# A change to a kernel

A Trainium2 kernel in raw Bass. Each change is traced through the code before it is run; then its result is given, and at the end why.

## The inputs

From the reference program:

~~~python
D_MODEL = 2048
BATCH = 1
SEQ = 512
DEPTH = 1
DEC_BATCH = 8
DEC_SEQ = 4
PAST_LEN = 4096
PAGE_SIZE = 128
N_META = 16
H_A = 4
DH_A = 128
D_A = H_A * DH_A
H_IDX = 16
D_IDX = 64
TOPK_MAX = 256
N_BUCKETS = 32
MAX_DIST = 128
Q_BLOCK = 128
H_B = 12
P_B = 64
D_B = H_B * P_B
N_B = 128
G_B = 2
CONV_W = 4
CONV_B = D_B + 2 * G_B * N_B
H_C = 6
DK_C = 128
DV_C = 128
D_C = H_C * DV_C
CONV_C = 2 * H_C * DK_C + H_C * DV_C
D_MIX = D_A + D_B + D_C
D_FF = 4 * D_MODEL
CHUNK = 64
EPS = 1e-6
ATTN_SCALE = DH_A ** -0.5
IDX_SCALE = (H_IDX * D_IDX) ** -0.5
SPLIT_SIZES = (D_A, D_A, D_A, H_IDX * D_IDX, D_IDX, H_IDX, D_B, CONV_B, H_B, CONV_C, D_C, H_C, H_C)
N_IN = sum(SPLIT_SIZES)
kernel_name = "hybrid_dsa_ssd_gdn_decode_step"
~~~

The reference program's inputs, by name, type and shape:

~~~text
x_prompt: float32 [1, 512, 2048]
x_sample: float32 [8, 4, 2048]
cache_k: float32 [1, 320, 128, 4, 128]
cache_v: float32 [1, 320, 128, 4, 128]
cache_kidx: float32 [1, 320, 128, 64]
page_table: int32 [8, 32]
state_ssm_conv: float32 [1, 8, 3, 1280]
state_ssm: float32 [1, 8, 12, 64, 128]
state_gdn_conv: float32 [1, 8, 3, 2304]
state_gdn: float32 [1, 8, 6, 128, 128]
meta_tokens: float32 [16, 2048]
rel_bias: float32 [32, 4]
norm_mix: float32 [1, 2048]
w_in: float32 [1, 2048, 7784]
q_norm: float32 [1, 128]
k_norm: float32 [1, 128]
ssm_conv_w: float32 [1, 4, 1280]
ssm_conv_b: float32 [1, 1280]
ssm_dt_bias: float32 [1, 12]
ssm_A_log: float32 [1, 12]
ssm_D: float32 [1, 12]
ssm_norm: float32 [1, 768]
gdn_conv_w: float32 [1, 4, 2304]
gdn_dt_bias: float32 [1, 6]
gdn_A_log: float32 [1, 6]
gdn_norm: float32 [1, 128]
w_out: float32 [1, 2048, 2048]
norm_mlp: float32 [1, 2048]
w_up: float32 [1, 2048, 8192]
w_down: float32 [1, 8192, 2048]
~~~

## The kernel

This version passes the check below. Parts that the changes do not touch are left out, as marked.

~~~python
from collections import namedtuple
from contextlib import ExitStack
import numpy as np
import concourse.bass as bass
from concourse import mybir
F32 = mybir.dt.float32
U32 = mybir.dt.uint32
I32 = mybir.dt.int32
ALU = mybir.AluOpType
ACT = mybir.ActivationFunctionType
AX = mybir.AxisListType
AP = bass.AP
P = 128
# ... lines 14 to 17 left out
DB, DT = 8, 4
# ... lines 19 to 21 left out
NT = [128, 128, 128, 128, TOK - 512]
TAIL = NT[4]
TAILP = TP - 512
HA, DH = 4, 128
DA = HA * DH
HI, DI = 16, 64
HB, PB, NB = 12, 64, 128
DBm = HB * PB
HC, DK = 6, 128
DC = HC * DK
# ... lines 32 to 34 left out
PAST, PAGE, PAGES = 4096, 128, 32
# ... lines 36 to 44 left out
N_Q, N_K, N_V, N_KI, N_WI, N_ZB, N_DT, N_ZC, N_A, N_B = 0, 512, 1024, 1536, 1600, 1616, 2384, 2396, 3164, 3170
NTM = 3176
# ... lines 47 to 68 left out
    for kind, segs, row in plan:
# ... lines 70 to 101 left out
    onehot = (t5_bucket_np(m)[None, :] == np.arange(32)[:, None]).astype(f)
# ... lines 103 to 124 left out
class LoadAndNorm:
    def __init__(self, nc, dram, sb):
        self.nc, self.dram, self.sb = nc, dram, sb
    def enter(self, ctx, stage, ps):
        sem = lambda n: ctx.enter_context(self.nc.semaphore(f"ln_{n}"))
        sbuf = lambda n, s: ctx.enter_context(self.nc.sbuf_tensor(f"ln_{n}", s, F32))
        self.xT, self.first3, self.tile = sbuf("xT", [P, KT, TOK]), sbuf("x_tok", [P, 3, D]), sbuf("tile", [P, 4, TOK])
        self.ss, self.rstd = sbuf("ss", [P, 5]), sbuf("rstd", [P, TOK])
# ... lines 133 to 141 left out
        flat = (self.stage if i == 3 else self.tile)[:, :, :].rearrange("p a b -> p (a b)")
# ... lines 143 to 157 left out
        ident = self.sb["ident"]
# ... lines 159 to 179 left out
    def squares(self, act):
        h, sb = self.sb["h"], self.sb
        for i in range(5):
            n = NT[i]
            act.wait_ge(self.x_in[i], 16 * len(tile_rows(i)))
            junk = h[0:n, i // 4, :, :].rearrange("p k t -> p (k t)")[:, D * (i % 4):D * (i % 4 + 1)]
            act.activation(junk.bitcast(F32R), self.x_tok(i)[0:n, :], ACT.Square, accum_out=self.ss[0:n, i:i + 1]
                           ).then_inc(self.squared, 1)
        act.wait_ge(self.squared, 5)
        for rows, cols in ((slice(0, P), slice(0, 4)), (slice(0, TAIL), slice(4, 5))):
            act.activation(self.ss[rows, cols], self.ss[rows, cols], ACT.Sqrt, bias=sb["eps"][rows, 0:1], scale=1.0 / D
                           ).then_inc(self.root, 1)
# ... lines 192 to 206 left out
        for rows, cols in ((slice(0, P), slice(0, 4)), (slice(0, TAIL), slice(4, 5))):
# ... lines 208 to 229 left out
def project_in(nc, dram, sb, plan, tag, banks, side=None, front=None):
# ... lines 231 to 233 left out
    with ExitStack() as ctx:
        sem = lambda n: ctx.enter_context(nc.semaphore(f"{tag}_{n}"))
        stage = ctx.enter_context(nc.sbuf_tensor(f"{tag}_stage", [P, 4, CH], F32))
        ps = [ctx.enter_context(nc.psum_tensor(f"{tag}_ps{n}", [P, CH], F32)) for n in range(banks)]
# ... lines 238 to 336 left out
        def _(act):
# ... lines 338 to 354 left out
            for n, ld in enumerate(loads):
                for x in range(outputs(ld)):
# ... lines 357 to 360 left out
                    else:
                        rows, cols = slice(0 if x < 4 else 64, P), ld.width
# ... lines 363 to 421 left out
class Chain:
    def __init__(self, eng, sem):
        self.eng, self.sem, self.n = eng, sem, 0
# ... lines 425 to 429 left out
T_X, T_B, T_GQ, T_GK, T_GV = 0, 6 * P, 8 * P, 14 * P, 20 * P
TM_COLS = 26 * P
RAW = 3 + TOK
XW = RAW + DB * 7
YW = XW - 3
def convolve(nc, dram, sb):
    with ExitStack() as ctx:
        sem = lambda n: ctx.enter_context(nc.semaphore(n))
        sbuf = lambda n, s: ctx.enter_context(nc.sbuf_tensor(n, s, F32))
        R = 4
# ... lines 440 to 448 left out
        par_in, zeroed = sem("conv_par_in"), sem("conv_zeroed")
        x_in = [sem(f"conv_x_in{n}") for n in range(R)]
        laid, first, conv, act_ready, turned = sem("laid"), sem("first_tap"), sem("conv_done"), sem("silu_ready"), sem("turned")
# ... lines 452 to 455 left out
        before = lambda f: sum(g < f for g in turned_f)
# ... lines 457 to 475 left out
        def _(pool):
# ... lines 477 to 481 left out
            for f in range(NCONV):
                x, own = xp[:, f % R], xp[:, f % R, RAW:XW].rearrange("p (b c) -> p b c", c=7)
# ... lines 484 to 493 left out
        def _(act):
            def silu(f):
                if F_B <= f < F_Q:
                    pass
                elif f >= R:
                    act.wait_ge(turned, before(f - R + 1))
                act.wait_ge(conv, f + 1)
                act.activation(dest(f)[:, 0:TP], y[:, f % 2, 0:TP], ACT.Silu)
                own = y[:, f % 2, RAW:RAW + DB * 7 - 3]
                src = AP(tensor=own.tensor, offset=own.offset, ap=[list(own.ap[0]), [7, DB], [1, DT]])
                act.activation(dest(f)[:, TP:TOK].rearrange("p (b t) -> p b t", t=DT), src, ACT.Silu
                               ).then_inc(act_ready, 1)
# ... lines 506 to 548 left out
        def _(pe):
            ident = sb["ident"]
# ... lines 551 to 567 left out
def bc(ap, shape):
    return ap.broadcast_to(shape)
def gates(nc, dram, consts, sb):
    with ExitStack() as ctx:
        sem = lambda n: ctx.enter_context(nc.semaphore(n))
        sbuf = lambda n, s: ctx.enter_context(nc.sbuf_tensor(n, s, F32))
# ... lines 574 to 577 left out
        squares, rn = sbuf("g_squares", [P, 2 * HC, P]), sb["rn"]
        ps = ctx.enter_context(nc.psum_tensor("g_ps", [P, 5, 36], F32))
        pe_ps = ctx.enter_context(nc.psum_tensor("g_el", [P, 13, 18], F32))
        par_in, cleared, raw_in, chain, exp_u, ln_w, exp_b, rate_ready, g_ready, sums, cums, done = (
            sem(f"g_{n}") for n in ("par_in", "cleared", "raw_in", "chain", "exp_u", "ln_w", "exp_b", "rate_ready",
                                    "g_ready", "sums", "cums", "done"))
        za, wr, sq_ready, summed, root = (sem(f"g_{n}") for n in ("za", "wr", "sq_ready", "summed", "root"))
# ... lines 585 to 587 left out
        def _(sp):
# ... lines 589 to 596 left out
            for i in range(5):
                rows = slice(P * i, P * i + NT[i])
# ... lines 599 to 698 left out
def scans(nc, dram, consts, sb):
    with ExitStack() as ctx:
        sem = lambda n: ctx.enter_context(nc.semaphore(f"sc_{n}"))
        sbuf = lambda n, s: ctx.enter_context(nc.sbuf_tensor(f"sc_{n}", s, F32))
        psum = lambda n: ctx.enter_context(nc.psum_tensor(f"sc_{n}", [P, 4, P], F32))
        tm, bcT, ys, yg, sT, st = (sb[n] for n in ("tm", "bcT", "y_ssd", "y_gdn", "sT", "st"))
        e_ps, a_ps, c_ps = [psum(f"e{n}") for n in range(4)], [psum(f"a{n}") for n in range(2)], [psum(f"c{n}") for n in range(2)]
        flat = lambda ps: ps[:, :, :].rearrange("p a b -> p (a b)")
# ... lines 707 to 740 left out
        def _(pe):
            ident = sb["ident"]
# ... lines 743 to 953 left out
        def _(dve):
# ... lines 955 to 1030 left out
            def inverses():
                yield
                for i in range(5):
                    n, m = NT[i], P * (i == 4)
                    qk = tm[0:n, i, T_GQ:T_GV].rearrange("p (h e) -> p h e", h=12)
# ... lines 1036 to 1099 left out
def scans_tail(nc, dram, sb):
    with ExitStack() as ctx:
        sem = lambda n: ctx.enter_context(nc.semaphore(f"tl_{n}"))
        sbuf = lambda n, s: ctx.enter_context(nc.sbuf_tensor(f"tl_{n}", s, F32))
        psum = lambda n: ctx.enter_context(nc.psum_tensor(f"tl_{n}", [P, 4, P], F32))
        tm, bcT, ys, yg, sT, st = (sb[n] for n in ("tm", "bcT", "y_ssd", "y_gdn", "sT", "st"))
        kbq, atT, ttT = sb["kbq_tail"], sb["atT_tail"], sb["ttT_tail"]
        e_ps, a_ps, c_ps = [psum(f"e{n}") for n in range(4)], [psum(f"a{n}") for n in range(2)], [psum(f"c{n}") for n in range(2)]
        flat = lambda ps: ps[:, :, :].rearrange("p a b -> p (a b)")
# ... lines 1109 to 1113 left out
        s_nat, s_smp = sb["s_nat"], used(0).rearrange("p (b c) -> p b c", b=DB)
# ... lines 1115 to 1128 left out
        parts = ((0, slice(0, 4)), (1, slice(4, 6)))
        nat = lambda ap: ap.rearrange("(q r) p n -> (r p) q n", r=2)
        block = ctx.enter_context(nc.Block())
        @block.sync
        def _(sp):
            for b in range(DB):
# ... lines 1135 to 1140 stand in the diff
            sp.dma_start(nat(dram["ssm_prompt"][0, 0]), s_out[:, :, :]).then_inc(saved, 16)
            sp.wait_ge(d["upd_out"], 12)
            for b in range(DB):
                sp.dma_start(dram["gdn_sample"][0, b].rearrange("h k v -> k h v"), st_smp[:, b]).then_inc(saved, 16)
            sp.wait_ge(s["upd_out"], 12)
            for b in range(DB):
                sp.dma_start(nat(dram["ssm_sample"][0, b]), s_nat[:, b]).then_inc(saved, 16)
        @block.gpsimd
        def _(pool):
# ... lines 1150 to 1154 left out
            for k in range(2):
                own = c_own[:, k, 1, TAILP:TAILP + DT]
                pool.tensor_copy(c_own[:, k, 0, 0:TAILP], bcT[:, 2 + k, 512:TP])
                pool.tensor_copy(AP(tensor=own.tensor, offset=own.offset, ap=[list(own.ap[0]), [TAIL + DT, DB], [1, DT]]),
                                 bcT[:, 2 + k, TP:TOK].rearrange("p (b t) -> p b t", b=DB)).then_inc(s["c_ready"], 1)
# ... lines 1160 to 1165 left out
            pool.tensor_tensor(h3(xdtw[0:n, :], HB), h3(xdt[:, :], HB),
                               bc(sb["wend"][0:n, 4, 0:12].unsqueeze(2), [n, HB, PB]), ALU.mult).then_inc(s["x_ready"], 1)
# ... lines 1168 to 1170 left out
            for z in range(2):
                part = slice(PB * z, PB * (z + 1))
                src = sb["el"][part, 5:13, 0:12].rearrange("p b (q r) -> p q b r", r=2)[:, :, :, z]
                pool.tensor_copy(el_nat[part, :, :], src).then_inc(s["el_ready"], 1)
# ... lines 1175 to 1183 left out
        def _(pe):
            ident = sb["ident"]
# ... lines 1186 to 1312 left out
        def _(dve):
# ... lines 1314 to 1368 left out
            def delta():
# ... lines 1370 to 1399 left out
                for x in range(12):
                    h, half = divmod(x, 2)
                    now = st_smp[:, 4 * half:4 * half + 4, h, :]
                    decay = sb["el"][:, 5 + 4 * half:9 + 4 * half, 12 + h:13 + h]
                    d_step(dve.tensor_tensor(now, now, bc(decay, [P, 4, P]), ALU.mult))
                    dve.wait_ge(d["upd"], x + 1)
# ... lines 1406 to 1455 stand in the diff
                    if i or k:
                        act.wait_ge(s["sq_b"], 2 * i + k)
                    if i and k == 0:
                        act.wait_ge(s["ss_c"], i)
                    act.activation(sq[0:n, 0:384], yb[0:n, i, 384 * k:384 * (k + 1)], ACT.Square,
# ... lines 1461 to 1537 stand in the diff
TM = TOK - META
UW = KB * P
HM = (TOK - META) // 2
def kept_half(h):
    return slice(h * HM, (h + 1) * HM)
def in_time(*streams):
    due = [next(stream, None) for stream in streams]
    while any(at is not None for at in due):
        who = min((at, n) for n, at in enumerate(due) if at is not None)[1]
# ... lines 1547 to 1557 left out
def attend_and_project(nc, dram, consts, sb):
    with ExitStack() as ctx:
        sem = lambda n: ctx.enter_context(nc.semaphore(f"ao_{n}"))
        sbuf = lambda n, s: ctx.enter_context(nc.sbuf_tensor(f"ao_{n}", s, F32))
# ... lines 1562 to 1566 left out
        mix = sb["mix"]
# ... lines 1568 to 1588 left out
        rows, keys = [P, P, P, P, TAILP], [P * (i + 1) for i in range(4)] + [TP]
# ... lines 1590 to 1601 left out
        for step in order:
# ... lines 1603 to 1630 left out
        def _(sp):
            new = dram["projN"]
            flat = lambda name: (dram[name].rearrange("a b t h d -> (a b t) (h d)") if len(dram[name].shape) == 5
# ... lines 1634 to 1655 left out
            def late_inputs():
# ... lines 1657 to 1661 left out
                skew = dram["skew"]
                for h in range(HA):
                    src = AP(tensor=skew.tensor, offset=skew[h].offset + 127, ap=[[767, P], [1, 640]])
# ... lines 1665 to 1867 left out
        def _(dve):
# ... lines 1869 to 1879 left out
            def sums():
                for n in range(UNITS):
                    yield unit_at(n + 1) + 3.0
                    dve.wait_ge(x_in[n % 4], 16 * (n // 4 + 1))
                    for half in range(2):
                        dst = xin[:, n % 4, kept_half(half)]
                        dve.wait_ge(s["product"], 2 * n + half + 1)
                        dve.tensor_tensor(dst, dst, w_ps[2 * (n % 2) + half][:, 0:HM], ALU.add).then_inc(s["added"], 1)
# ... lines 1888 to 2009 left out
SEG = PAST // 2
RING = 8
WINS = 8
# ... lines 2013 to 2019 stand in the diff
def sample_constants():
    r = np.arange(NROW)
    tok, h = r // HA, r % HA
    b, t = tok // DT, tok % DT
    own = (h[:, None, None] == np.arange(HA)[None, :, None]) & (b[:, None, None] == np.arange(TS)[None, None, :] // DT)
    rows = np.concatenate([(np.arange(P) % 32)[:, None], (PAST + t)[:, None], h[:, None] == np.arange(HA),
                           b[:, None] == np.arange(DB), own.reshape(NROW, NROW)], axis=1)
# ... lines 2027 to 2032 left out
def sample_scores(nc, dram, consts, sb):
    with ExitStack() as ctx:
        sem = lambda n: ctx.enter_context(nc.semaphore(f"ss_{n}"))
        sbuf = lambda n, s, t=F32: ctx.enter_context(nc.sbuf_tensor(f"ss_{n}", s, t))
# ... lines 2037 to 2054 left out
        def _(sp):
            for q in range(4):
                sp.dma_start(pt_i[32 * q:32 * (q + 1), :], dram["pages_q"][q].partition_broadcast(32)
                             ).then_inc(s["par_in"], 16)
            sp.dma_start(sb["c_rows"][:, :], consts["c_rows"]).then_inc(s["par_in"], 16)
            sp.dma_start(sb["c_toks"][:, :], consts["c_toks"]).then_inc(s["par_in"], 16)
            for x in range(2):
                src = dram["projT"][0:HI * DI, TP:TOK].rearrange("(h d) t -> d h t", d=DI)
                sp.dma_start(qs[64 * x:64 * (x + 1), :, :], src).then_inc(s["q_in"], 16)
# ... lines 2064 to 2193 left out
def sample_inputs(nc, dram, sb):
    with ExitStack() as ctx:
        sem = lambda n: ctx.enter_context(nc.semaphore(f"si_{n}"))
        sbuf = lambda n, s: ctx.enter_context(nc.sbuf_tensor(f"si_{n}", s, F32))
        gains, sq, ss = sbuf("gains", [TS, 2, DH]), sbuf("sq", [TS, 8, DH]), sbuf("ss", [TS, 8])
        ps = ctx.enter_context(nc.psum_tensor("si_ps", [P, 8, TS], F32))
# ... lines 2200 to 2226 left out
        def _(dve):
# ... lines 2228 to 2231 left out
            dve.tensor_reduce(ss[:, :], sq[:, :, :], AX.X, ALU.add).then_inc(s["summed"], 1)
            dve.wait_ge(s["root"], 1)
# ... lines 2234 to 2239 left out
            last.then_inc(s["normed"], 1)
            dve.wait_ge(s["turned"], 1)
# ... lines 2242 to 2244 left out
        def _(pe):
            pe.wait_ge(s["normed"], 1)
            for x in range(8):
                last = pe.transpose(ps[:, x, :], qkv[:, DH * x:DH * (x + 1)], sb["ident"][0:TS, 0:TS])
            last.then_inc(s["turned"], 1)
class Choose:
    dve_lows = 1000
    def __init__(self, nc, sb):
        self.nc, self.sb = nc, sb
    def enter(self, ctx):
        self.chain = ctx.enter_context(self.nc.semaphore("cf_chain"))
    def vector(self, dve):
        step = Chain(dve, self.chain)
# ... lines 2258 to 2268 left out
    def tensor(self, pe, place):
        pass
    def scalar(self, act, place):
        pass
    def gpsimd(self, pool):
        return iter(())
    def pool_steps(self, n):
# ... lines 2276 to 2283 stand in the diff
        psum = lambda n: ctx.enter_context(nc.psum_tensor(f"as_{n}", [P, 512], F32))
        self.pos, self.dead, self.phys, self.hit, self.capped = (
            sbuf(n, [TS, w]) for n, w in (("pos", NSEL), ("dead", NSEL), ("phys", TOPS), ("hit", TOPS), ("capped", TOPS)))
# ... lines 2287 to 2289 left out
        self.rows, self.qb, self.prod = sbuf("rows", [P, RING, DA]), sbuf("qb", [P, 4, DA]), sbuf("prod", [P, 2, DA])
        self.lt, self.own, self.p_t = sbuf("lt", [P, 2, NROW]), sbuf("own", [P, NROW]), sbuf("p_t", [P, 2, NROW])
# ... lines 2292 to 2294 left out
        self.o, self.oT = sbuf("o", [P, DH]), sbuf("oT", [P, HA, TS])
        more = sbuf("more", [P, 2 * DA])
        halves = self.qb[:, :, :].rearrange("p (y x) d -> p y (x d)", y=2)
# ... lines 2298 to 2303 stand in the diff
        self.n_ps, self.t_ps = small[:, 128:256], small[:, 256:384]
        self.rep_ps, self.pT_ps = pos_bank[:, 0:NSEL], pos_bank[:, 0:3 * NROW].rearrange("p (x r) -> p x r", x=3)
        self.dead_ps, self.l_ps = dead_bank[:, 0:NSEL], dead_bank[:, 0:2 * NROW]
        self.turned_ps = [dead_bank, pos_bank, small[:, 384:512]]
# ... lines 2308 to 2314 stand in the diff
        self.units = [(j, x) for j in range(TS) for x in range(2)]
        self.N = len(self.units)
    def gathers_by(self, n):
# ... lines 2318 to 2345 left out
    def sync(self, sp, n):
        queued = lambda n: min(TS, (self.gathers_by(n - 1) + 1) // 2)
        for j in range(queued(n - 1), queued(n)):
            if j >= 4:
                sp.wait_ge(self.s["multiplied"], 2 * (j - 3))
            sp.dma_start(self.qb[:, j % 4, :], self.dram["q_rows"][j].partition_broadcast(P)).then_inc(self.q_in[j % 4], 16)
        if n == FIRST_TILE:
            for x, name in enumerate(("q_norm", "k_norm")):
                sp.dma_start(self.gains[:, x, :], self.dram[name][0].partition_broadcast(P)).then_inc(self.s["gains_in"], 16)
        i = n - FIRST_TILE - 5
        if 0 <= i < 5:
# ... lines 2357 to 2365 stand in the diff
            if i < 3:
# ... lines 2367 to 2376 stand in the diff
        n = NT[i]
        qk3 = self.qk[i % 3][0:n, :].rearrange("p (h e) -> p h e", h=8)
        dve.wait_ge(self.s["root"], i + 1)
        step(dve.reciprocal(self.ss[0:n, :], self.ss[0:n, :]))
        step(dve.tensor_tensor(qk3, qk3, bc(self.ss[0:n, :].unsqueeze(2), [n, 8, DH]), ALU.mult))
# ... lines 2382 to 2384 left out
        last.then_inc(self.s["normed"], 1)
    def vector(self, dve):
        s, N, sb = self.s, self.N, self.sb
        pos, dead, phys, hit, capped, jump = self.pos, self.dead, self.phys, self.hit, self.capped, self.jump
        bias, near, dist, drop, p, o, prod = self.bias, self.near, self.dist, self.drop, self.p, self.o, self.prod
        col = lambda at, n=1: sb["c_rows"][:, at:at + n]
        step = Chain(dve, s["chain"])
# ... lines 2392 to 2449 left out
        own = self.own[:, :]
# ... lines 2451 to 2460 left out
        dve.tensor_tensor(self.pn[:, :, :], bc(p[:, TOPS:].unsqueeze(1), [P, DB, DT]),
                          bc(col(R_BATCH, DB).unsqueeze(2), [P, DB, DT]), ALU.mult).then_inc(s["p_ready"], 1)
# ... lines 2463 to 2466 left out
        for i in range(6):
            yield SHARE
            if i == 0:
                dve.wait_ge(s["gains_in"], 32)
# ... lines 2471 to 2473 left out
            if i < 5:
                dve.wait_ge(s["sq_ready"], i + 1)
                dve.tensor_reduce(self.ss[0:NT[i], :], self.sq[0:NT[i], :, :], AX.X, ALU.add).then_inc(s["summed"], 1)
# ... lines 2477 to 2479 left out
        for h in range(1, HA):
            ins = dve.scalar_tensor_tensor(out=o[:, :], in0=self.o_ps[:, DH * h:DH * (h + 1)], scalar=col(R_HEAD + h),
                                           in1=o[:, :], op0=ALU.mult, op1=ALU.add)
            if h < HA - 1:
                step(ins)
            else:
# ... lines 2486 to 2493 stand in the diff
        s = self.s
        if place == AT_SOFTMAX:
            act.wait_ge(s["mx_ready"], 1)
            act.activation(self.p[:, :], self.p[:, :], ACT.Exp, bias=self.mx[:, 0:1], accum_out=self.den[:, 0:1]
                           ).then_inc(s["exp_ready"], 1)
        i = (place - 2 * FIRST_TILE) // 2
        if place % 2 == 0 and 1 <= i <= 5:
            act.wait_ge(s["summed"], i)
            act.activation(self.ss[0:NT[i - 1], :], self.ss[0:NT[i - 1], :], ACT.Sqrt, bias=self.sb["eps"][0:NT[i - 1], 0:1],
                           scale=1.0 / DH).then_inc(s["root"], 1)
        if place % 2 == 0 and 0 <= i < 5:
            act.wait_ge(self.qk_in[i % 3], 48 * (i // 3 + 1))
            act.activation(self.sq[0:NT[i], :, :], self.qk[i % 3][0:NT[i], :].rearrange("p (h e) -> p h e", h=8), ACT.Square
                           ).then_inc(s["sq_ready"], 1)
# ... lines 2508 to 2516 left out
        i = (place - 2 * FIRST_TILE - 5) // 2
        if place % 2 == 1 and 0 <= i < 5:
            n = NT[i]
            act.wait_ge(s["qk_turned"], i + 1)
            if i:
                act.wait_ge(s["att_saved"], 16 * i)
            for x in range(2):
                act.activation(self.turn_out[:, 4 * x:4 * x + 4, 0:n],
                               self.turned_ps[x].rearrange("p (h t) -> p h t", h=HA)[:, :, 0:n], ACT.Copy)
            act.activation(self.turn_out[:, 8, 0:n], self.turned_ps[2][:, 0:n], ACT.Copy).then_inc(s["turn_copied"], 1)
# ... lines 2527 to 2532 stand in the diff
            pe.wait_ge(s["pos_ready"], 1)
            rep = sb["c_toks"][rows_of(0), T_REP:T_REP + NROW]
            pe.matmul(self.rep_ps, rep, self.pos[:, :], start=True, stop=True)
            pe.matmul(self.dead_ps, rep, self.dead[:, :], start=True, stop=True).then_inc(s["spread"], 1)
        if place == AT_PLACES:
# ... lines 2538 to 2565 left out
        if place % 2 == 1 and 0 <= i < 5:
            n = NT[i]
            pe.wait_ge(s["normed"], i + 1)
            pe.wait_ge(s["pT_ready"], 1)
            if i:
                pe.wait_ge(s["turn_copied"], i)
            for x in range(2):
                for h in range(HA):
                    pe.transpose(self.turned_ps[x][:, P * h:P * h + n], self.qk[i % 3][0:n, DA * x + DH * h:DA * x + DH * (h + 1)],
# ... lines 2575 to 2580 stand in the diff
BANKS = 8
GROUPS, GT = 8, FF // 8 // P
PER = GT * P // 128
KEPT = [128, 128, 128, 128, TS]
KA = DA // P
WIDE = CHUNK_W // KA
NCH = D // WIDE
def output_and_mlp(nc, dram, sb):
    with ExitStack() as ctx:
        sem = lambda n: ctx.enter_context(nc.semaphore(f"om_{n}"))
        sbuf = lambda n, s: ctx.enter_context(nc.sbuf_tensor(f"om_{n}", s, F32))
        x, h, hid = sbuf("x", [P, KT, TM]), sbuf("h", [P, 2, KT, TM]), sbuf("hid", [P, 2, GT, TM])
        ring, raw, relu = sbuf("ring", [P, 2, 2, CHUNK_W]), sbuf("raw", [P, PARTS, CHUNK_W // PARTS]), sbuf("relu", [P, 4, HM])
        ps = [ctx.enter_context(nc.psum_tensor(f"om_ps{n}", [P, CH], F32)) for n in range(BANKS)]
# ... lines 2595 to 2599 left out
        masked, h_hi, lo_even, lo_odd, sq_ready, summed, rstd_ready, gained, scaled, masked_r = (
            sem(n) for n in ("masked", "h_hi", "lo_even", "lo_odd", "sq_ready", "summed", "rstd_ready", "gained",
# ... lines 2602 to 2607 left out
        mix = hid[:, :, :, :].rearrange("p a k t -> p (a k) t")
        place = lambda n: KT - KA + n if n < KA else n - KA
# ... lines 2610 to 2627 left out
        def _(sp):
            def load(n, part_of):
                for q in range(PARTS):
                    if not (isinstance(n, int) and n == 0):
                        sp.wait_ge(split[q], n)
                    src = part_of(q)
# ... lines 2634 to 2854 left out
        def _(act):
            def tile_high(n):
                act.wait_ge(masked, n + 1)
                act.activation(f32r(h[:, 0, place(n), :]), tile[:, 2 + n % 2, :], ACT.Copy).then_inc(h_hi, 1)
            for k in range(KA):
                tile_high(k)
            for k in range(KT):
                for half in range(2):
                    act.wait_ge(evac[2 * (k % 3) + half], k // 3 + 1)
                if k >= 2:
                    act.wait_ge(summed, k - 1)
                act.activation(square_tile(k), x[:, k, :], ACT.Square).then_inc(sq_ready, 1)
# ... lines 2867 to 2881 left out
            for i in range(5):
                act.wait_ge(tm_out, 4 * i + 4)
                yp, ys, rows = dram["y_prompt"][0], dram["y_sample"].rearrange("b t d -> (b t) d"), y_tok(i)
                if i < 4:
                    act.dma_start(yp[P * i:P * (i + 1), :], rows).then_inc(y_out[i], 16)
                else:
                    act.dma_start(ys, rows[0:TS, :]).then_inc(y_out[i], 16)
            for i in range(5):
                act.wait_ge(y_out[i], 16)
def build(nc, dram, consts):
    with ExitStack() as ctx:
        sbuf = lambda n, s, t=F32: ctx.enter_context(nc.sbuf_tensor(n, s, t))
        sb = {}
        for name, cols in (("ident", P), ("ones", P), ("eps", 1)):
# ... lines 2896 to 2901 stand in the diff
        with nc.Block() as block:
            @block.sync
            def _(sp):
                sp.dma_start(sb["ident"][:, :], consts["c_ident"]).then_inc(const_in, 16)
                sp.dma_start(sb["ones"][:, :], consts["c_ones"]).then_inc(const_in, 16)
# ... lines 2907 to 2911 left out
        with ExitStack() as projection:
            own = lambda n, s, t=F32: projection.enter_context(nc.sbuf_tensor(n, s, t))
            sb["h"], sb["w_ring"] = own("h", [P, 2, KT, TOK]), own("w_ring", [P, 2, 2, CHUNK_W])
            sb["w_raw"], sb["w_mask"] = (own(n, [P, PARTS, CHUNK_W // PARTS]) for n in ("w_raw", "w_mask"))
            plan = chunk_plan()
            project_in(nc, dram, sb, plan[0:3], "pi", BANKS, front=LoadAndNorm(nc, dram, sb))
            own = lambda n, s, t=F32: projection.enter_context(nc.sbuf_tensor(f"sm_{n}", s, t))
            for name, shape in (("ssc", [2 * TS, SEG + DT]), ("c_rows", [P, R_OWN + NROW]), ("c_toks", [2 * TS, T_NEWPOS + DT]),
                                ("s_qkv", [TS, 3 * DA]), ("s_qT", [P, NROW]), ("s_kT", [P, NROW]), ("relh", [P, 32]),
                                ("best", [2 * TS, TOPS]), ("best_b", [TS, TOPS])):
                sb[name] = own(name, shape)
            sb["pages"], sb["idx"] = own("pages", [TS, PAGES], I32), own("idx", [2 * TS, TOPS], U32)
            sb["idx_b"] = own("idx_b", [TS, TOPS], U32)
# ... lines 2925 to 2931 stand in the diff
            own = lambda n, s: mixers.enter_context(nc.sbuf_tensor(n, s, F32))
            for name, shape in (("g", [P, 5, 18]), ("dt", [P, 5, 12]), ("beta", [P, 5, 6]), ("cum", [P, 5, 36]),
                                ("eq", [P, 5, 18]), ("ecum", [P, 5, 18]), ("wend", [P, 5, 18]), ("el", [P, 13, 18]),
                                ("ssm_d", [P, 12]), ("upto", [P, 2 * P]), ("same", [P, 2 * P]), ("members", [P, 9]),
                                ("y_ssd", [P, 5, DBm]), ("y_gdn", [P, 5, DC]), ("rn", [P, 5, 12])):
                sb[name] = own(name, shape)
            with ExitStack() as inputs:
                own = lambda n, s: inputs.enter_context(nc.sbuf_tensor(n, s, F32))
                for name, shape in (("tm", [P, 5, TM_COLS]), ("bcT", [P, 4, TOK]), ("sT", [P, DBm]), ("st", [P, HC, P]),
                                    ("kbq_tail", [P, HC, 2, TAIL]), ("atT_tail", [P, HC, TAIL]), ("ttT_tail", [P, HC, TAIL])):
                    sb[name] = own(name, shape)
# ... lines 2943 to 2953 stand in the diff
        output_and_mlp(nc, dram, sb)
_INS = ["x_prompt", "x_sample", "cache_k", "cache_v", "cache_kidx", "page_table", "state_ssm_conv", "state_ssm",
        "state_gdn_conv", "state_gdn", "meta_tokens", "rel_bias", "norm_mix", "w_in", "q_norm", "k_norm",
        "ssm_conv_w", "ssm_conv_b", "ssm_dt_bias", "ssm_A_log", "ssm_D", "ssm_norm", "gdn_conv_w", "gdn_dt_bias",
        "gdn_A_log", "gdn_norm", "w_out", "norm_mlp", "w_up", "w_down"]
_LAID_OUT = ("norm_mix", "norm_mlp", "ssm_conv_w", "ssm_conv_b", "gdn_conv_w", "state_ssm_conv", "state_gdn_conv")
_OUTS = [
    ("y_prompt", (1, SEQ, D)), ("y_sample", (DB, DT, D)),
    ("k_prompt", (1, 1, TP, HA, DH)), ("v_prompt", (1, 1, TP, HA, DH)), ("kidx_prompt", (1, 1, TP, DI)),
# ... lines 2963 to 2968 left out
def kernel(**inputs):
# ... lines 2970 to 2974 left out
    arrays, dram, consts = {}, {}, {}
    def given(name, a):
        arrays[name] = a
        return nc.dram_tensor(name, a.shape, _mybir.dt.from_np(a.dtype), kind="ExternalInput").ap()
# ... lines 2979 to 2994 left out
        consts[name] = given(name, a)
    for name, shape in _OUTS:
        dram[name] = nc.dram_tensor(f"out_{name}", shape, F32, kind="ExternalOutput").ap()
    dram["projT"] = nc.dram_tensor("projT", (R_CONV + NCONV * P, TOK), F32).ap()
    dram["projN"] = nc.dram_tensor("projN", (TOK, NTM), F32).ap()
    dram["skew"] = nc.dram_tensor("skew", (HA, P * 768), F32).ap()
# ... lines 3001 to 3007 left out
~~~

## The check

Each version is built for the chip and then run in the instruction-level simulator with its race detector on. The run must end, and the outputs must be finite and agree with the reference within bounds. A version can fail by a data race, a semaphore race, a deadlock, NaN or inf, wrong values, a read of memory that it has not written, or a refusal by the build. The simulator fills memory that was never written with NaN and refuses most reads of bytes that still belong to an earlier tile.

## Change 1, to the kernel above

~~~diff
--- before.py
+++ after.py
@@ -1135,6 +1135,10 @@
                 sp.dma_start(st_smp[:, b], dram["state_gdn"][0, b].rearrange("h k v -> k h v")).then_inc(d["loaded"], 16)
             for b in range(DB):
                 sp.dma_start(s_nat[:, b], nat(dram["state_ssm"][0, b])).then_inc(loaded, 16)
+            for i in range(3):
+                rows = slice(P * i, P * (i + 1))
+                sp.dma_start(sb["z_first"][:, i, 0:DBm], dram["projN"][rows, N_ZB:N_ZB + DBm]).then_inc(sb["z_in"][i], 16)
+                sp.dma_start(sb["z_first"][:, i, DBm:], dram["projN"][rows, N_ZC:N_ZC + DC]).then_inc(sb["z_in"][i], 16)
             sp.wait_ge(d["st_ready"], 1)
             sp.dma_start(dram["gdn_prompt"][0, 0].rearrange("h k v -> k h v"), st[:, :, :]).then_inc(saved, 16)
             sp.wait_ge(s["sT_out"], 2)
@@ -1406,50 +1410,35 @@
                     dve.tensor_tensor(now, now, a_ps[x % 2][:, :, :], ALU.add).then_inc(d["upd_out"], 1)
                 yield
             in_turns(ORDER, ssd(), delta())
-def gate_and_norm(nc, dram, consts, sb):
+def gate_and_norm(nc, dram, sb):
     with ExitStack() as ctx:
         sem = lambda n: ctx.enter_context(nc.semaphore(f"gn_{n}"))
         sbuf = lambda n, s: ctx.enter_context(nc.sbuf_tensor(f"gn_{n}", s, F32))
-        z, norm_b, norm_c = sbuf("z", [P, 5, 2 * DBm]), sbuf("norm_b", [P, DBm]), sbuf("norm_c", [P, DK])
+        z_last, norm_b, norm_c = sbuf("z", [P, 2, 2 * DBm]), sbuf("norm_b", [P, DBm]), sbuf("norm_c", [P, DK])
         sq, ss, mix = sb["sT"], sbuf("ss", [P, 5, 8]), sb["mix"]
-        ps = [ctx.enter_context(nc.psum_tensor(f"gn_ps{n}", [P, 4, P], F32)) for n in range(4)]
-        names = ("par_in", "silu", "gated", "norm_c_done", "cleared", "sq_b", "sq_c", "ss_c", "root", "inv", "normed", "turned",
+        ps = [ctx.enter_context(nc.psum_tensor(f"gn_ps{n}", [P, 4, P], F32)) for n in range(8)]
+        names = ("b_in", "c_in", "silu", "gated", "norm_c_done", "cleared", "sq_b", "sq_c", "ss_c", "root", "normed", "turned",
                  "out", "chain")
         s = {n: sem(n) for n in names}
-        z_in = [sem(f"z_in{i}") for i in range(5)]
+        z_in = sb["z_in"] + [sem("z_in3"), sem("z_in4")]
+        z = [sb["z_first"][:, i, :] for i in range(3)] + [z_last[:, i, :] for i in range(2)]
         yb, yc = sb["y_ssd"], sb["y_gdn"]
-        rb, onehot = sbuf("rb", [32, HA]), sb["bcT"][0:32, 2:4, :].rearrange("p a t -> p (a t)")[:, 0:768]
-        rows_of_bias = mix[:, :, :].rearrange("p k t -> p (k t)")[:, 0:HA * 768].rearrange("p (h m) -> p h m", h=HA)
-        row_ps = [ctx.enter_context(nc.psum_tensor(f"gn_row{n}", [P, 384], F32)) for n in range(2)]
-        bias_in, row, row_out, skewed = (sem(n) for n in ("bias_in", "row", "row_out", "skewed"))
         block = ctx.enter_context(nc.Block())
         @block.sync
         def _(sp):
-            sp.dma_start(rb[:, :], dram["rel_bias"]).then_inc(bias_in, 16)
-            sp.dma_start(onehot, consts["c_onehot"]).then_inc(bias_in, 16)
-            sp.dma_start(norm_b[:, :], dram["ssm_norm"][0].partition_broadcast(P)).then_inc(s["par_in"], 16)
-            sp.dma_start(norm_c[:, :], dram["gdn_norm"][0].partition_broadcast(P)).then_inc(s["par_in"], 16)
-            for i in range(5):
-                rows = slice(P * i, P * i + NT[i])
-                sp.dma_start(z[0:NT[i], i, 0:DBm], dram["projN"][rows, N_ZB:N_ZB + DBm]).then_inc(z_in[i], 16)
-                sp.dma_start(z[0:NT[i], i, DBm:], dram["projN"][rows, N_ZC:N_ZC + DC]).then_inc(z_in[i], 16)
-            for h in range(HA):
-                sp.wait_ge(row_out, 2 * h + 2)
-                sp.dma_start(dram["skew"][h].rearrange("(p m) -> p m", p=P), rows_of_bias[:, h, :]).then_inc(skewed, 16)
-            sp.wait_ge(skewed, 16 * HA)
             sp.wait_ge(sb["states_saved"], 288)
         @block.scalar
         def _(act):
-            for x in range(8):
-                act.wait_ge(row, x + 1)
-                act.activation(rows_of_bias[:, x // 2, 384 * (x % 2):384 * (x % 2 + 1)], row_ps[x % 2][:, :], ACT.Copy
-                               ).then_inc(row_out, 1)
-            for i in range(5):
-                n = NT[i]
+            act.dma_start(norm_c[:, :], dram["gdn_norm"][0].partition_broadcast(P)).then_inc(s["c_in"], 16)
+            for i in (3, 4):
+                rows = slice(P * i, P * i + NT[i])
+                act.dma_start(z[i][0:NT[i], 0:DBm], dram["projN"][rows, N_ZB:N_ZB + DBm]).then_inc(z_in[i], 16)
+                act.dma_start(z[i][0:NT[i], DBm:], dram["projN"][rows, N_ZC:N_ZC + DC]).then_inc(z_in[i], 16)
+            act.dma_start(norm_b[:, :], dram["ssm_norm"][0].partition_broadcast(P)).then_inc(s["b_in"], 16)
+            def silu(i):
                 act.wait_ge(z_in[i], 32)
-                act.activation(z[0:n, i, :], z[0:n, i, :], ACT.Silu).then_inc(s["silu"], 1)
-            act.wait_ge(s["cleared"], 1)
-            for i in range(5):
+                act.activation(z[i][0:NT[i], :], z[i][0:NT[i], :], ACT.Silu).then_inc(s["silu"], 1)
+            def squares(i):
                 n = NT[i]
                 act.wait_ge(s["gated"], i + 1)
                 for k in range(2):
@@ -1461,77 +1450,85 @@
                                    accum_out=ss[0:n, i, k:k + 1]).then_inc(s["sq_b"], 1)
                 act.wait_ge(s["sq_b"], 2 * i + 2)
                 act.activation(sq[0:n, :], yc[0:n, i, :], ACT.Square).then_inc(s["sq_c"], 1)
+            for i in range(3):
+                silu(i)
+            act.wait_ge(s["cleared"], 1)
+            for i in range(2):
+                squares(i)
+            for i in (3, 4):
+                silu(i)
+            for i in (2, 3, 4):
+                squares(i)
             act.wait_ge(s["sq_b"], 10)
             act.wait_ge(s["ss_c"], 5)
             act.activation(ss[:, :, 0:2], ss[:, :, 0:2], ACT.Sqrt, bias=sb["eps"][:, 0:1], scale=1.0 / 384
                            ).then_inc(s["root"], 1)
             act.activation(ss[:, :, 2:8], ss[:, :, 2:8], ACT.Sqrt, bias=sb["eps"][:, 0:1], scale=1.0 / DK
                            ).then_inc(s["root"], 1)
+            for i in range(5):
+                m = NT[i]
+                for g in range(3):
+                    c = 3 * i + g
+                    act.wait_ge(s["turned"], c + 1)
+                    act.activation(mix[:, 4 * g:4 * g + 4, P * i:P * i + m], ps[c % 8][:, :, 0:m], ACT.Copy
+                                   ).then_inc(s["out"], 1)
         @block.gpsimd
         def _(pool):
-            pool.wait_ge(s["par_in"], 32)
+            pool.wait_ge(s["c_in"], 16)
             for i in range(5):
                 n = NT[i]
                 pool.wait_ge(s["silu"], i + 1)
-                zc = z[0:n, i, DBm:].rearrange("p (h e) -> p h e", h=HC)
+                zc = z[i][0:n, DBm:].rearrange("p (h e) -> p h e", h=HC)
                 pool.tensor_tensor(zc, zc, bc(norm_c[0:n, :].unsqueeze(1), [n, HC, DK]), ALU.mult
                                    ).then_inc(s["norm_c_done"], 1)
         @block.vector
         def _(dve):
             step = Chain(dve, s["chain"])
-            dve.wait_ge(s["par_in"], 32)
             dve.memset(ss[:, :, :], 1.0).then_inc(s["cleared"], 1)
-            for i in range(5):
+            def gate(i):
                 n = NT[i]
                 dve.wait_ge(s["silu"], i + 1)
-                dve.tensor_tensor(yb[0:n, i, :], yb[0:n, i, :], z[0:n, i, 0:DBm], ALU.mult).then_inc(s["gated"], 1)
-            dve.wait_ge(s["cleared"], 1)
-            for i in range(5):
+                dve.tensor_tensor(yb[0:n, i, :], yb[0:n, i, :], z[i][0:n, 0:DBm], ALU.mult).then_inc(s["gated"], 1)
+            def sums(i):
                 n = NT[i]
                 dve.wait_ge(s["sq_c"], i + 1)
                 dve.tensor_reduce(ss[0:n, i, 2:8], sq[0:n, :].rearrange("p (h e) -> p h e", h=HC), AX.X, ALU.add
                                   ).then_inc(s["ss_c"], 1)
+            dve.wait_ge(s["cleared"], 1)
+            for i in range(3):
+                gate(i)
+            for i in range(2):
+                sums(i)
+            for i in (3, 4):
+                gate(i)
+            for i in (2, 3, 4):
+                sums(i)
+            dve.wait_ge(s["b_in"], 16)
             dve.wait_ge(s["root"], 2)
             step(dve.reciprocal(ss[:, :, :], ss[:, :, :]))
-            dve.wait_ge(s["norm_c_done"], 5)
-            for i in range(6):
-                if i < 5:
-                    n = NT[i]
-                    for k in range(2):
-                        part = slice(384 * k, 384 * (k + 1))
-                        dve.scalar_tensor_tensor(out=yb[0:n, i, part], in0=yb[0:n, i, part], scalar=ss[0:n, i, k:k + 1],
-                                                 in1=norm_b[0:n, part], op0=ALU.mult, op1=ALU.mult)
-                    y3 = yc[0:n, i, :].rearrange("p (h e) -> p h e", h=HC)
-                    step(dve.tensor_tensor(y3, y3, bc(ss[0:n, i, 2:8].unsqueeze(2), [n, HC, DK]), ALU.mult))
-                    dve.tensor_tensor(yc[0:n, i, :], yc[0:n, i, :], z[0:n, i, DBm:], ALU.mult).then_inc(s["normed"], 1)
-                if i:
-                    for g in range(3):
-                        c = 3 * (i - 1) + g
-                        m = NT[i - 1]
-                        dve.wait_ge(s["turned"], c + 1)
-                        if c == 0:
-                            dve.wait_ge(skewed, 16 * HA)
-                        dve.tensor_copy(mix[:, 4 * g:4 * g + 4, P * (i - 1):P * (i - 1) + m], ps[c % 4][:, :, 0:m]
-                                        ).then_inc(s["out"], 1)
+            for i in range(5):
+                n = NT[i]
+                for k in range(2):
+                    part = slice(384 * k, 384 * (k + 1))
+                    dve.scalar_tensor_tensor(out=yb[0:n, i, part], in0=yb[0:n, i, part], scalar=ss[0:n, i, k:k + 1],
+                                             in1=norm_b[0:n, part], op0=ALU.mult, op1=ALU.mult)
+                y3 = yc[0:n, i, :].rearrange("p (h e) -> p h e", h=HC)
+                step(dve.tensor_tensor(y3, y3, bc(ss[0:n, i, 2:8].unsqueeze(2), [n, HC, DK]), ALU.mult))
+                dve.wait_ge(s["norm_c_done"], i + 1)
+                dve.tensor_tensor(yc[0:n, i, :], yc[0:n, i, :], z[i][0:n, DBm:], ALU.mult).then_inc(s["normed"], 1)
         @block.tensor
         def _(pe):
-            pe.wait_ge(bias_in, 32)
-            for x in range(8):
-                if x >= 2:
-                    pe.wait_ge(row_out, x - 1)
-                pe.matmul(row_ps[x % 2][:, :], bc(rb[:, x // 2:x // 2 + 1], [32, P]),
-                          onehot[:, 384 * (x % 2):384 * (x % 2 + 1)], start=True, stop=True).then_inc(row, 1)
             for i in range(5):
                 n = NT[i]
                 pe.wait_ge(s["normed"], i + 1)
                 for g in range(3):
                     c = 3 * i + g
-                    if c >= 4:
-                        pe.wait_ge(s["out"], c - 3)
+                    if c >= 8:
+                        pe.wait_ge(s["out"], c - 7)
                     for x in range(4):
                         f = 4 * g + x
                         src = (yb if f < 6 else yc)[0:n, i, P * (f % 6):P * (f % 6 + 1)]
-                        last = pe.transpose(ps[c % 4][:, x, 0:n], src, sb["ident"][0:n, 0:n])
+                        last = pe.transpose(ps[c % 8][:, x, 0:n], src, sb["ident"][0:n, 0:n])
                     last.then_inc(s["turned"], 1)
 KB = 12
 UNITS = D // P
@@ -2013,7 +2010,7 @@
 VALUES = 6
 SHARE = 105
 DVE_LOWS = 19
-FIRST_TILE = 18
+FIRST_TILE, AT_BIAS = 18, 51
 AT_SPREAD, AT_PLACES, AT_LOGITS, AT_SOFTMAX, AT_WEIGHTS, AT_VALUES, AT_OUT = 8, 7, 37, 36, 39, 40, 54
 def rows_of(segment):
     return slice(TS * segment, TS * (segment + 1))
@@ -2276,8 +2273,8 @@
         return 0
 class AttendSample:
     dve_lows = DVE_LOWS
-    def __init__(self, nc, dram, sb):
-        self.nc, self.dram, self.sb = nc, dram, sb
+    def __init__(self, nc, dram, consts, sb):
+        self.nc, self.dram, self.consts, self.sb = nc, dram, consts, sb
     def enter(self, ctx):
         nc = self.nc
         sbuf = lambda n, s, t=F32: ctx.enter_context(nc.sbuf_tensor(f"as_{n}", s, t))
@@ -2298,6 +2295,8 @@
         self.qk = [halves[:, 0, :], halves[:, 1, :], more[:, :]]
         self.ki2 = [ap.rearrange("p (x d) -> p x d", x=2) for ap in (self.near[:, 0:P], self.near[:, P:2 * P], self.dist[:, 0:P])]
         self.sq, self.ss = self.prod[:, :, :].rearrange("p x (h e) -> p (x h) e", e=DH), sbuf("ss", [P, 8])
+        self.onehot, self.rb = self.qk[0][0:32, 0:768], sbuf("rb", [32, HA])
+        self.bias_rows = [self.prod[:, :, :].rearrange("p x d -> p (x d)")[:, 0:768], self.qk[2][:, 0:768]]
         self.gains, self.turn_out = sbuf("gains", [P, 2, DH]), sbuf("turn_out", [P, 9, P])
         small, pos_bank, dead_bank, self.o_ps = psum("small"), psum("pos_bank"), psum("dead_bank"), psum("o_bank")
         self.off_ps = small[:, 0:2 * TS].rearrange("p (x t) -> p x t", x=2)
@@ -2308,7 +2307,10 @@
         names = ("chain", "phys_ready", "pos_ready", "off_turned", "spread", "offs_ready", "own_logits",
                  "multiplied", "reduced", "near_done", "lt_turned", "mx_ready", "exp_ready", "p_ready", "p_turned", "pT_ready",
                  "win_zeroed", "win_ready", "pv", "o_ready", "o_turned", "oT_ready",
-                 "gains_in", "sq_ready", "summed", "root", "normed", "qk_turned", "turn_copied", "k_saved", "att_saved")
+                 "gains_in", "sq_ready", "summed", "root", "normed", "qk_turned", "turn_copied", "att_saved",
+                 "bias_in", "row", "row_out")
+        self.skewed = [ctx.enter_context(nc.semaphore(f"as_skewed{n}")) for n in range(2)]
+        self.k_saved = [ctx.enter_context(nc.semaphore(f"as_k_saved{n}")) for n in range(3)]
         self.qk_in = [ctx.enter_context(nc.semaphore(f"as_qk_in{n}")) for n in range(3)]
         self.s = {n: ctx.enter_context(nc.semaphore(f"as_{n}")) for n in names}
         self.rows_in, self.q_in = self.sb["gathered"][0:RING], self.sb["gathered"][RING + 4:RING + 8]
@@ -2357,9 +2359,13 @@
             flat = lambda name: self.dram[name].rearrange("a b t h d -> (a b t) (h d)")
             rows = NT[i] if i < 4 else TAILP
             sp.wait_ge(self.s["normed"], i + 1)
-            sp.dma_start(flat("k_prompt")[P * i:P * i + rows, :], self.qk[i % 3][0:rows, DA:]).then_inc(self.s["k_saved"], 16)
+            sp.dma_start(flat("k_prompt")[P * i:P * i + rows, :], self.qk[i % 3][0:rows, DA:]).then_inc(self.k_saved[i % 3], 16)
             if i == 4:
-                sp.dma_start(flat("k_sample"), self.qk[i % 3][TAILP:TAIL, DA:]).then_inc(self.s["k_saved"], 16)
+                sp.dma_start(flat("k_sample"), self.qk[i % 3][TAILP:TAIL, DA:]).then_inc(self.k_saved[i % 3], 16)
+        if n == FIRST_TILE + 9:
+            sp.wait_ge(self.s["qk_turned"], 4)
+            sp.wait_ge(self.k_saved[0], 32)
+            sp.dma_start(self.onehot, self.consts["c_onehot"]).then_inc(self.s["bias_in"], 16)
         i = n - FIRST_TILE - 2
         if 0 <= i < 5:
             tok = slice(P * i, P * i + NT[i])
@@ -2367,10 +2373,11 @@
                 sp.wait_ge(self.s["multiplied"], self.N)
             else:
                 sp.wait_ge(self.s["qk_turned"], i - 2)
-                sp.wait_ge(self.s["k_saved"], 16 * (i - 2))
+                sp.wait_ge(self.k_saved[i % 3], 16)
             sp.dma_start(self.qk[i % 3][0:NT[i], :], self.dram["projN"][tok, 0:2 * DA]).then_inc(self.qk_in[i % 3], 16)
             if i == 0:
                 sp.wait_ge(self.s["near_done"], 1)
+                sp.dma_start(self.rb[:, :], self.dram["rel_bias"]).then_inc(self.s["bias_in"], 16)
             for x in range(2):
                 sp.dma_start(self.ki2[i % 3][0:NT[i], x, :], self.dram["projN"][tok, N_KI:N_KI + DI]).then_inc(self.qk_in[i % 3], 16)
     def normalise(self, dve, i, step):
@@ -2486,8 +2493,11 @@
                 ins.then_inc(s["o_ready"], 1)
         dve.wait_ge(s["o_turned"], 1)
         dve.tensor_copy(self.oT[:, :, :], self.t_ps.rearrange("p (t h) -> p h t", h=HA)).then_inc(s["oT_ready"], 1)
-        dve.wait_ge(s["k_saved"], 16 * 6)
+        for n, count in enumerate((32, 48, 16)):
+            dve.wait_ge(self.k_saved[n], count)
         dve.wait_ge(s["att_saved"], 16 * 5)
+        for n in range(2):
+            dve.wait_ge(self.skewed[n], 32)
     def values(self, group):
         return range(VALUES * group, min(self.N, VALUES * (group + 1))) if group >= 0 else range(0)
     def scalar(self, act, place):
@@ -2527,6 +2537,22 @@
             act.wait_ge(s["turn_copied"], i + 1)
             act.dma_start(self.dram["attT"].rearrange("p (x t) -> p x t", x=9)[:, :, P * i:P * i + n], self.turn_out[:, :, 0:n]
                           ).then_inc(s["att_saved"], 16)
+        h = place - AT_BIAS
+        if 0 <= h < HA:
+            rows = self.bias_rows[h % 2]
+            if h == 0:
+                act.wait_ge(s["summed"], 5)
+            if h == 1:
+                act.wait_ge(s["qk_turned"], 5)
+                act.wait_ge(self.k_saved[2], 16)
+            if h >= 2:
+                act.wait_ge(self.skewed[h % 2], 16)
+            for x in range(2):
+                act.wait_ge(s["row"], 2 * h + x + 1)
+                act.activation(rows[:, 384 * x:384 * (x + 1)], self.turned_ps[x][:, 0:384], ACT.Copy).then_inc(s["row_out"], 1)
+            act.wait_ge(s["row_out"], 2 * h + 2)
+            act.dma_start(self.dram["skew"][h].rearrange("(p m) -> p m", p=P), rows
+                          ).then_inc(self.skewed[h % 2], 16)
     def tensor(self, pe, place):
         s, sb, N, eye = self.s, self.sb, self.N, self.sb["ident"]
         if place == AT_SPREAD:
@@ -2575,6 +2601,16 @@
                                  eye[0:n, 0:n])
             pe.transpose(self.turned_ps[2][:, 0:n], self.ki2[i % 3][0:n].rearrange("p x d -> p (x d)"), eye[0:n, 0:n]
                          ).then_inc(s["qk_turned"], 1)
+        h = place - AT_BIAS
+        if 0 <= h < HA:
+            if h == 0:
+                pe.wait_ge(s["bias_in"], 32)
+                pe.wait_ge(s["turn_copied"], 5)
+            for x in range(2):
+                if h:
+                    pe.wait_ge(s["row_out"], 2 * (h - 1) + x + 1)
+                pe.matmul(self.turned_ps[x][:, 0:384], bc(self.rb[:, h:h + 1], [32, P]), self.onehot[:, 384 * x:384 * (x + 1)],
+                          start=True, stop=True).then_inc(s["row"], 1)
         if place == AT_OUT:
             pe.wait_ge(s["o_ready"], 1)
             pe.transpose(self.t_ps, self.o[:, :], eye[:, :]).then_inc(s["o_turned"], 1)
@@ -2896,6 +2932,7 @@
             sb[name] = sbuf(name, [P, cols])
         sb["g_mix"], sb["g_mlp"] = sbuf("g_mix", [P, KT]), sbuf("g_mlp", [P, KT])
         sb["gathered"] = [ctx.enter_context(nc.semaphore(f"gathered{n}")) for n in range(RING + 9)]
+        sb["z_in"] = [ctx.enter_context(nc.semaphore(f"z_in{n}")) for n in range(3)]
         sb["states_saved"] = ctx.enter_context(nc.semaphore("states_saved"))
         const_in = sb["const_in"] = ctx.enter_context(nc.semaphore("const_in"))
         sb["n_const"] = 4
@@ -2925,7 +2962,7 @@
             sample_scores(nc, dram, consts, sb)
             project_in(nc, dram, sb, plan[3:9], "pq", BANKS, side=Choose(nc, sb))
             sample_inputs(nc, dram, sb)
-            project_in(nc, dram, sb, plan[9:], "pm", 4, side=AttendSample(nc, dram, sb))
+            project_in(nc, dram, sb, plan[9:], "pm", 4, side=AttendSample(nc, dram, consts, sb))
         clear_semaphores(nc, sb)
         handed = ctx.enter_context(ExitStack())
         with ExitStack() as mixers:
@@ -2943,11 +2980,11 @@
                 convolve(nc, dram, sb)
                 gates(nc, dram, consts, sb)
                 scans(nc, dram, consts, sb)
-                sb["s_nat"] = own("s_nat", [P, DB, 6, NB])
+                sb["s_nat"], sb["z_first"] = own("s_nat", [P, DB, 6, NB]), own("z_first", [P, 3, 2 * DBm])
                 scans_tail(nc, dram, sb)
                 clear_semaphores(nc, sb)
                 sb["mix"] = handed.enter_context(nc.sbuf_tensor("mix", [P, KB, TOK], F32, side="right"))
-                gate_and_norm(nc, dram, consts, sb)
+                gate_and_norm(nc, dram, sb)
         attend_and_project(nc, dram, consts, sb)
         handed.close()
         clear_semaphores(nc, sb)
~~~

### Trace

1. Hunks in order.
- scans_tail sync: two DMAs each fill `z_first[:, 0..2]` and increment `sb["z_in"][i]`.
- gate_and_norm setup: `z` becomes `z_first` plus `z_last`; `ps` goes to 8 banks; the bias-row code, `par_in` and `skewed` leave; `b_in`, `c_in` arrive.
- gate_and_norm bodies: loads move to act; silu/squares and gate/sums interleave; the `mix` copies move to act; PE uses `c % 8`.
- `AT_BIAS = 51`; `consts` reaches AttendSample.
- enter: `onehot` aliases `qk[0]`; `bias_rows` alias `prod` and `qk[2]`; new `rb`; `k_saved` becomes three semaphores; `skewed` two; `bias_in`, `row`, `row_out`.
- sync: k stores per slot, `onehot` load at n = 27, `rb` load.
- vector end waits; scalar and tensor bias stages on `turned_ps[0..1]`.
- build: `z_in` semaphores, `z_first`.

2. `z_in` lifetime. The three semaphores live at the outer level and reach 32 from DMAs issued in scans_tail. `clear_semaphores(nc, sb)` runs between that and `act.wait_ge(z_in[i], 32)`. If it zeroes them, act hangs or the clear races the DMA. Its body is left out, so this stays open. The `z_first` loads are issued before `wait_ge(d["st_ready"], 1)`, and their only reader waits for the full 32.

3. gate_and_norm interleave. Act: silu 0,1,2; squares 0,1; silu 3,4; squares 2,3,4. DVE: memset; gate 0,1,2; sums 0,1; gate 3,4; sums 2,3,4. Is there a cycle? squares(1) needs `gated` 2 and `ss_c` 1; sums(0) needs only `sq_c` 1. gate(3) needs `silu` 4, issued after squares(1), which depends on nothing later than sums(0). squares(2) needs `ss_c` 2, from sums(1), before gate(3). squares(3) needs `gated` 4 and `ss_c` 3; sums(2) follows gate(4), which needs `silu` 5, already issued. The counters still count in tile order, and the chain ends.

4. Removed waits. `par_in` 32 is replaced: pool waits `c_in` 16 before reading `norm_c`, and DVE waits `b_in` 16 before `norm_b`. `norm_c_done` 5 becomes i+1 directly before the read of `z[i][0:n, DBm:]`. The `skewed` wait guarded `mix` against `rows_of_bias`, which no longer lives there. `ss` memset against sums: DVE keeps `wait_ge(s["cleared"], 1)`.

5. PSUM in gate_and_norm. Eight tiles of 4·128·4 = 2048 bytes are exactly 8 banks, with `row_ps` gone. c = 8 rewrites `ps[0]` after `out` ≥ 1, the copy of c = 0; c = 14 rewrites `ps[6]` after `out` ≥ 7, the copy of c = 6. Act reads after `turned` ≥ c+1. ScalarE reading PSUM into SBUF is legal. Act's copies follow its Sqrt, which `normed` depends on, so no cycle arises.

6. SBUF. `z_first` takes 3·1536·4 = 18432 bytes during scans_tail. In gate_and_norm 18432 + 12288 = 30720 equals the old `z`. The scans_tail total cannot be formed from the printed lines.

7. `k_saved` counts. Slot 0: tiles 0, 3 give 32. Slot 1: tile 1, tile 4, `k_sample` give 48. Slot 2: tile 2 gives 16. These match (32, 48, 16). The reload of tile 3 waits slot 0 ≥ 16; its second increment needs `normed` 4, downstream of that reload, so only tile 0's store can meet it. Tile 4 on slot 1 is the same shape of argument with `normed` 5.

8. Sync order. Store of tile i is at n = 23+i, load at n = 20+i, store first within a call. At n = 23 store 0 precedes load 3; at n = 24 store 1 precedes load 4. At n = 27 the `onehot` load waits `qk_turned` 4 and `k_saved[0]` 32 (store 3, issued at n = 26). All readers of tile 3 in `qk[0]` are then done: Square and normalise lie behind `normed` 4. The shape [32, 768] fits the 1024 columns of `halves[:, 0, :]`.

9. `bias_in`. `rb` gives 16 and `onehot` gives 16; PE waits 32, the full count.

10. PE writes to `turned_ps[0]` (`dead_bank`) and `[1]` (`pos_bank`), 384 columns, `start=True`. h = 0 waits `turn_copied` 5, so act has read tile 4 out. h = 1, x = 0 waits `row_out` 1; h = 3, x = 1 waits `row_out` 6, the copy of h = 2, x = 1. While PE writes one bank act reads the other. `l_ps` and `pT_ps` also alias these banks; tile transposes already wait `pT_ready`, and `turn_copied` 5 lies after them. Tile 4's PE place, if it follows act's formula, is 36+5+8 = 49 < 51; that line is left out.

11. Act writes `bias_rows[0]`, inside `prod`/`sq`. Last reader is `tensor_reduce` of tile 4, closed by `wait_ge(s["summed"], 5)`. The last writer is act's Square of tile 4, upstream of that reduce. The use of `prod` by the multiply stage precedes the first Square through `act.wait_ge(s["mx_ready"], 1)` at `AT_SOFTMAX`.

12. Act writes `bias_rows[1]` = `qk[2][:, 0:768]`, holding tile 2's q and the first 256 columns of k. PE's transposes are closed by `qk_turned` 5, the k store by `k_saved[2]` 16, DVE's normalise by `normed` upstream of both. Whether `more` has another user is in left-out lines 2298 to 2303 context and gathers; none is printed.

13. Reuse and store. h = 2 waits `skewed[0]` 16, whose only earlier increment is h = 0's DMA; h = 3 does so on `skewed[1]`. Each DMA waits `row_out` 2h+2, attached to the copies themselves. DVE ends on 32 for both, so `skew` is complete before attend_and_project reads it. Source [128, 768] matches the destination.

14. Places. h = 3 falls at place 54 = `AT_OUT`, which the passing code reaches for PE; the block sits before the `AT_OUT` transpose and waits `row_out` 5 and 6 from act place 53. Act needs places 51 to 54 too; the calling loop in project_in is left out. The new waits of PE on act point only to place p−1 or earlier, and act at p waits PE at p. How the two numberings interleave with evacuation is not printed.

15. Weighing. No printed line yields a certain fault. Open points, all in left-out code: `clear_semaphores` treatment of `z_in` (race or hang), SBUF room in scans_tail, semaphore count, and the place range on act. The riskiest new access is act's overwrite of `qk[2]` at h = 1, closed by `act.wait_ge(s["qk_turned"], 5)` and `act.wait_ge(self.k_saved[2], 16)`. The forecast is a pass.

Verdict before the run: it passes the check (chance of passing: 66 in 100).

### Result

The version passed the check.

## Why change 1 passed

A near version failed with a semaphore race:

~~~text
SemaphoreRace: Activation (I-9316) waits for semaphore $249 as_skewed >= 16, which can be met by Activation (I-9296) (incremented it to 16) and also by Activation (I-9314) (incremented it to 32): on hardware the wait may pass after either.
~~~

From that version to this one:

~~~diff
--- before.py
+++ after.py
@@ -2309,5 +2309,6 @@
                  "win_zeroed", "win_ready", "pv", "o_ready", "o_turned", "oT_ready",
                  "gains_in", "sq_ready", "summed", "root", "normed", "qk_turned", "turn_copied", "att_saved",
-                 "bias_in", "row", "row_out", "skewed")
+                 "bias_in", "row", "row_out")
+        self.skewed = [ctx.enter_context(nc.semaphore(f"as_skewed{n}")) for n in range(2)]
         self.k_saved = [ctx.enter_context(nc.semaphore(f"as_k_saved{n}")) for n in range(3)]
         self.qk_in = [ctx.enter_context(nc.semaphore(f"as_qk_in{n}")) for n in range(3)]
@@ -2496,5 +2497,6 @@
             dve.wait_ge(self.k_saved[n], count)
         dve.wait_ge(s["att_saved"], 16 * 5)
-        dve.wait_ge(s["skewed"], 16 * HA)
+        for n in range(2):
+            dve.wait_ge(self.skewed[n], 32)
     def values(self, group):
         return range(VALUES * group, min(self.N, VALUES * (group + 1))) if group >= 0 else range(0)
@@ -2545,10 +2547,11 @@
                 act.wait_ge(self.k_saved[2], 16)
             if h >= 2:
-                act.wait_ge(s["skewed"], 16 * (h - 1))
+                act.wait_ge(self.skewed[h % 2], 16)
             for x in range(2):
                 act.wait_ge(s["row"], 2 * h + x + 1)
                 act.activation(rows[:, 384 * x:384 * (x + 1)], self.turned_ps[x][:, 0:384], ACT.Copy).then_inc(s["row_out"], 1)
             act.wait_ge(s["row_out"], 2 * h + 2)
-            act.dma_start(self.dram["skew"][h].rearrange("(p m) -> p m", p=P), rows).then_inc(s["skewed"], 16)
+            act.dma_start(self.dram["skew"][h].rearrange("(p m) -> p m", p=P), rows
+                          ).then_inc(self.skewed[h % 2], 16)
     def tensor(self, pe, place):
         s, sb, N, eye = self.s, self.sb, self.N, self.sb["ident"]
~~~

The most fragile place is the reuse of the two `bias_rows` buffers in `AttendSample.scalar`. At h = 2 act overwrites `bias_rows[0]`, the source of h = 0's store to `skew`; at h = 3 it overwrites `bias_rows[1]`, the source of h = 1's store. The guard is `act.wait_ge(self.skewed[h % 2], 16)`, with the store incrementing `self.skewed[h % 2]`. Before that wait, only the store of h − 2 has been issued on that semaphore, so 16 means that store has completed. DVE closes both with 32.

The near version had one semaphore and `act.wait_ge(s["skewed"], 16 * (h - 1))`. At h = 2 this is the `as_skewed >= 16` of the message, with two stores in flight. I-9296 and I-9314 are likely the stores of h = 0 and h = 1. Either can meet the wait.

The rule comes from the message and from the Trainium skill, "DMA: Bandwidth & Descriptors": completion is not in issue order for one issuing engine, two DMAs in flight on one semaphore can fill each other's count, and each in-flight slot needs its own semaphore. On a chip the h = 2 copies could then overwrite rows still being read (not run). The three `k_saved` semaphores follow the same rule.

The trace in hindsight. Step 13 decided it: the "only earlier increment" of `skewed[0]` is h = 0's store. Step 7 did the same for `k_saved`. Step 15 ranked the `qk[2]` overwrite riskiest, while the near version broke at the `skewed` wait.

Step 12 is false in "left-out lines 2298 to 2303": that code is printed in the diff, where `more` appears only in `self.qk`.

Steps 2, 6, 10 and 14 rested on left-out lines. The pass settles, for the build and the simulator, that `z_in` still meets its wait for 32 after `clear_semaphores`, that SBUF and semaphores suffice, and that act reaches places 51 to 54 without a cycle.

To carry over. When a change stores by DMA from rotating buffers and a partial-count wait guards a buffer's reuse, list every DMA issued on that semaphore before the wait. If a DMA that the count is not meant to include, and that is not ordered after the counted ones, can supply part of the count, the wait does not show that the buffer is free.
